# A change to a kernel

A Trainium2 kernel in Tile. Each change is traced through the code before it is run; then its result is given, and at the end why.

## The reference

~~~python
import math
import jax, jax.numpy as jnp
from jax import lax
import numpy as np
D_MODEL = 1024
BATCH = 1
SEQ = 1024
DEPTH = 1
CHUNK = 64
N_MIXERS = 2
EXPAND = 2
D_INNER = EXPAND * D_MODEL
SC_WIDTH = 3
SSD_HEAD_DIM = 64
SSD_HEADS = D_INNER // SSD_HEAD_DIM
SSD_GROUPS = 8
SSD_HPG = SSD_HEADS // SSD_GROUPS
SSD_STATE = 128
SSD_CONV = 4
SSD_XBC = D_INNER + 2 * SSD_GROUPS * SSD_STATE
SSD_IN = D_INNER + SSD_XBC + SSD_HEADS
N_SC_LAYERS = (DEPTH + N_MIXERS - 1) // N_MIXERS
N_SSD_LAYERS = DEPTH // N_MIXERS
EPS = 1e-6
kernel_name = "hybrid_shortconv_ssd_sandwich"
def rms_norm(x, g):
    xf = x.astype(jnp.float32)
    y = xf * lax.rsqrt(jnp.mean(xf * xf, axis=-1, keepdims=True) + EPS)
    return (y * g.astype(jnp.float32)).astype(x.dtype)
def causal_dwconv(u, w):
    width, ch = w.shape
    return lax.conv_general_dilated(
        u, w[:, None, :].astype(u.dtype), window_strides=(1,),
        padding=[(width - 1, 0)], dimension_numbers=("NWC", "WIO", "NWC"),
        feature_group_count=ch)
def short_conv_mixer(u, w_in, conv_w, w_out):
    z, bg, cg, v = jnp.split(u @ w_in.astype(u.dtype), 4, axis=-1)
    y = bg * causal_dwconv(cg * v, conv_w) * jax.nn.silu(z)
    return y @ w_out.astype(u.dtype)
def ssd_chunked(x, dt, a, bm, cm):
    bsz, seqlen = x.shape[0], x.shape[1]
    nc = seqlen // CHUNK
    x = x.astype(jnp.float32).reshape(bsz, nc, CHUNK, SSD_GROUPS, SSD_HPG, SSD_HEAD_DIM)
    dt = dt.reshape(bsz, nc, CHUNK, SSD_GROUPS, SSD_HPG)
    a = a.reshape(SSD_GROUPS, SSD_HPG)
    bm = bm.astype(jnp.float32).reshape(bsz, nc, CHUNK, SSD_GROUPS, SSD_STATE)
    cm = cm.astype(jnp.float32).reshape(bsz, nc, CHUNK, SSD_GROUPS, SSD_STATE)
    a_cum = jnp.cumsum(dt * a, axis=2)
    xdt = x * dt[..., None]
    ac = jnp.moveaxis(a_cum, 2, -1)
    seg = ac[..., :, None] - ac[..., None, :]
    mask = jnp.tril(jnp.ones((CHUNK, CHUNK), dtype=bool))
    decay = jnp.exp(jnp.where(mask, seg, -jnp.inf))
    cb = jnp.einsum("bclgn,bcsgn->bcgls", cm, bm)
    y_diag = jnp.einsum("bcgkls,bcsgkp->bclgkp", cb[:, :, :, None] * decay, xdt)
    decay_states = jnp.exp(a_cum[:, :, -1:] - a_cum)
    states = jnp.einsum("bclgn,bclgk,bclgkp->bcgkpn", bm, decay_states, xdt)
    chunk_decay = jnp.exp(a_cum[:, :, -1])
    def step(h, inp):
        s, d = inp
        return h * d[..., None, None] + s, h
    h0 = jnp.zeros((bsz, SSD_GROUPS, SSD_HPG, SSD_HEAD_DIM, SSD_STATE), jnp.float32)
    _, h_prev = lax.scan(step, h0, (jnp.moveaxis(states, 1, 0), jnp.moveaxis(chunk_decay, 1, 0)))
    h_prev = jnp.moveaxis(h_prev, 0, 1)
    y_off = jnp.einsum("bclgn,bcgkpn,bclgk->bclgkp", cm, h_prev, jnp.exp(a_cum))
    return (y_diag + y_off).reshape(bsz, seqlen, SSD_HEADS, SSD_HEAD_DIM)
def ssd_mixer(u, w_in, conv_w, conv_b, dt_bias, a_log, d_skip, norm_w, w_out):
    bsz, seqlen, _ = u.shape
    proj = u @ w_in.astype(u.dtype)
    z = proj[..., :D_INNER]
    xbc = proj[..., D_INNER:D_INNER + SSD_XBC]
    dt_raw = proj[..., D_INNER + SSD_XBC:]
    xbc = jax.nn.silu(causal_dwconv(xbc, conv_w) + conv_b.astype(u.dtype))
    gn = SSD_GROUPS * SSD_STATE
    xs = xbc[..., :D_INNER]
    bm = xbc[..., D_INNER:D_INNER + gn]
    cm = xbc[..., D_INNER + gn:]
    dt = jax.nn.softplus(dt_raw.astype(jnp.float32) + dt_bias.astype(jnp.float32))
    a = -jnp.exp(a_log.astype(jnp.float32))
    y = ssd_chunked(xs, dt, a, bm, cm)
    y = y + d_skip.astype(jnp.float32)[:, None] * xs.astype(jnp.float32).reshape(
        bsz, seqlen, SSD_HEADS, SSD_HEAD_DIM)
    yg = (y.reshape(bsz, seqlen, D_INNER) * jax.nn.silu(z.astype(jnp.float32)))
    yg = yg.reshape(bsz, seqlen, SSD_GROUPS, D_INNER // SSD_GROUPS)
    yg = yg * lax.rsqrt(jnp.mean(yg * yg, axis=-1, keepdims=True) + EPS)
    yg = yg.reshape(bsz, seqlen, D_INNER) * norm_w.astype(jnp.float32)
    return yg.astype(u.dtype) @ w_out.astype(u.dtype)
def setup_inputs(seed: int = 0) -> dict:
    key = jax.random.key(seed)
    ks = jax.random.split(key, 16)
    f32 = jnp.float32
    x = jax.random.normal(ks[0], (BATCH, SEQ, D_MODEL), f32)
    pre_norm = 1.0 + 0.02 * jax.random.normal(ks[1], (DEPTH, D_MODEL), f32)
    post_norm = 1.0 + 0.02 * jax.random.normal(ks[2], (DEPTH, D_MODEL), f32)
    sc_w_in = jax.random.normal(ks[3], (N_SC_LAYERS, D_MODEL, 4 * D_INNER), f32) * D_MODEL ** -0.5
    sc_conv_w = jax.random.normal(ks[4], (N_SC_LAYERS, SC_WIDTH, D_INNER), f32) * SC_WIDTH ** -0.5
    sc_w_out = jax.random.normal(ks[5], (N_SC_LAYERS, D_INNER, D_MODEL), f32) * D_INNER ** -0.5
    ssd_w_in = jax.random.normal(ks[6], (N_SSD_LAYERS, D_MODEL, SSD_IN), f32) * D_MODEL ** -0.5
    ssd_conv_w = jax.random.normal(ks[7], (N_SSD_LAYERS, SSD_CONV, SSD_XBC), f32) * SSD_CONV ** -0.5
    ssd_conv_b = 0.01 * jax.random.normal(ks[8], (N_SSD_LAYERS, SSD_XBC), f32)
    dt0 = jnp.exp(jax.random.uniform(ks[9], (N_SSD_LAYERS, SSD_HEADS), f32,
                                     math.log(1e-3), math.log(1e-1)))
    ssd_dt_bias = dt0 + jnp.log(-jnp.expm1(-dt0))
    ssd_a_log = jnp.log(jax.random.uniform(ks[10], (N_SSD_LAYERS, SSD_HEADS), f32, 1.0, 16.0))
    ssd_d_skip = 1.0 + 0.1 * jax.random.normal(ks[11], (N_SSD_LAYERS, SSD_HEADS), f32)
    ssd_norm = 1.0 + 0.02 * jax.random.normal(ks[12], (N_SSD_LAYERS, D_INNER), f32)
    ssd_w_out = jax.random.normal(ks[13], (N_SSD_LAYERS, D_INNER, D_MODEL), f32) * D_INNER ** -0.5
    return {"x": x, "pre_norm": pre_norm, "post_norm": post_norm,
            "sc_w_in": sc_w_in, "sc_conv_w": sc_conv_w, "sc_w_out": sc_w_out,
            "ssd_w_in": ssd_w_in, "ssd_conv_w": ssd_conv_w, "ssd_conv_b": ssd_conv_b,
            "ssd_dt_bias": ssd_dt_bias, "ssd_a_log": ssd_a_log, "ssd_d_skip": ssd_d_skip,
            "ssd_norm": ssd_norm, "ssd_w_out": ssd_w_out}
def reference(x, pre_norm, post_norm, sc_w_in, sc_conv_w, sc_w_out, ssd_w_in, ssd_conv_w,
              ssd_conv_b, ssd_dt_bias, ssd_a_log, ssd_d_skip, ssd_norm, ssd_w_out):
    h = x
    for i in range(DEPTH):
        u = rms_norm(h, pre_norm[i])
        j = i // N_MIXERS
        if i % N_MIXERS == 0:
            m = short_conv_mixer(u, sc_w_in[j], sc_conv_w[j], sc_w_out[j])
        else:
            m = ssd_mixer(u, ssd_w_in[j], ssd_conv_w[j], ssd_conv_b[j], ssd_dt_bias[j],
                          ssd_a_log[j], ssd_d_skip[j], ssd_norm[j], ssd_w_out[j])
        h = h + rms_norm(m, post_norm[i])
    return h
_drawn_inputs = setup_inputs
def setup_inputs(seed=0):
    import zlib
    import numpy as np
    out = dict(_drawn_inputs(seed))
    spreads = {}
    factors = {}
    for name, (base, spread) in spreads.items():
        noise = np.random.default_rng([zlib.crc32(name.encode()), seed]).standard_normal(out[name].shape)
        drawn = base * np.exp(spread * noise) if base else spread * noise
        out[name] = __import__('jax').numpy.asarray(drawn.astype(out[name].dtype))
    for name, factor in factors.items():
        out[name] = (out[name] * factor).astype(out[name].dtype)
    return out
~~~

## The kernel

This version passes the check below.

~~~python
from contextlib import ExitStack
import concourse.bass as bass
import concourse.tile as tile
from concourse import mybir
from concourse.masks import make_identity
from concourse._compat import with_exitstack
F32 = mybir.dt.float32
F32R = mybir.dt.float32r
BF16 = mybir.dt.bfloat16
AF = mybir.ActivationFunctionType
ALU = mybir.AluOpType
EPS = 1e-6
WARM = 14
@with_exitstack
def kernel_body(
    ctx: ExitStack,
    tc: tile.TileContext,
    x: bass.AP,
    pre_norm: bass.AP,
    post_norm: bass.AP,
    w_in: bass.AP,
    conv_w: bass.AP,
    w_out: bass.AP,
    out: bass.AP,
):
    nc = tc.nc
    P = 128
    _, L, D = x.shape
    CI = w_out.shape[1]
    NT = L // P
    NK = D // P
    NC = CI // P
    HB = 512
    NE = D // HB
    TAPS = conv_w.shape[1]
    KH = NK // 2
    TH = NT // 2
    Z, BG, CG, V = 0, 1, 2, 3
    assert L == 2 * HB and D == 2 * HB and NK == NT == 8
    xf = x.rearrange("b l d -> (b l) d")
    of = out.rearrange("b l d -> (b l) d")
    wiv = w_in[0].rearrange("(k p) n -> p k n", p=P)
    wov = w_out[0].rearrange("(c p) n -> p c n", p=P)
    const = ctx.enter_context(tc.tile_pool(name="const", bufs=1))
    small = ctx.enter_context(tc.tile_pool(name="small", bufs=2))
    up = ctx.enter_context(tc.tile_pool(name="up", bufs=7))
    wp = ctx.enter_context(tc.tile_pool(name="wp", bufs=3))
    raw = ctx.enter_context(tc.tile_pool(name="raw", bufs=3))
    psum = ctx.enter_context(tc.tile_pool(name="psum", bufs=8, space=bass.MemoryType.PSUM))
    dram = ctx.enter_context(tc.tile_pool(name="dram", bufs=1, space=bass.MemoryType.DRAM))
    ctx.enter_context(tc.manual_schedule())
    def bank(name):
        return psum.tile([P, HB], F32, tag="bank", name=name)
    def flat(t):
        return t.rearrange("p a b -> p (a b)")
    ident = const.tile([P, P], F32, tag="ident", name="ident")
    eps_t = const.tile([P, 1], F32, tag="eps_t", name="eps_t")
    cw = const.tile([P, TAPS * NC], F32, tag="cw", name="cw")
    CH = NC // 2
    SK = {"c": 0, "e": 1, "f": 2, "d": 3}
    TK = {"d": 0, "e": 1, "g": 2, "c": 3}
    y_d = dram.tile([P, NC, L], F32, tag="y_d", name="y_d")
    s_d = dram.tile([P, 4, CH, HB], F32, tag="s_d", name="s_d")
    t_d = dram.tile([P, 4, CH, HB], F32, tag="t_d", name="t_d")
    def rstd_start(ss, name, n=1):
        sd = small.tile([P, n], F32, tag=f"sd{n}", name=f"sd_{name}")
        nc.scalar.activation(sd, ss, AF.Sqrt, bias=eps_t)
        return sd, ss, name, n
    def rstd_finish(started):
        sd, ss, name, n = started
        def col(tag):
            return small.tile([P, n], F32, tag=f"{tag}{n}", name=f"{tag}_{name}")
        ve, r0, r2, nt, hr, rs = (col(tag) for tag in ("ve", "r0", "r2", "nt", "hr", "rs"))
        nc.vector.tensor_scalar(ve, ss, EPS, None, op0=ALU.add)
        nc.vector.reciprocal(r0, sd)
        nc.vector.tensor_mul(r2, r0, r0)
        nc.vector.tensor_scalar(hr, r0, -0.5, None, op0=ALU.mult)
        nc.vector.tensor_mul(nt, r2, ve)
        nc.vector.scalar_tensor_tensor(rs, nt, 3.0, hr, op0=ALU.subtract, op1=ALU.mult)
        return rs
    PAIRS = [(c, tys) for c in range(NC) for tys in ((CG, V), (Z, BG))]
    raws, sums, wt = {}, {}, {}
    def fetch(p, rows=(0, 1)):
        if p >= len(PAIRS):
            return
        c, tys = PAIRS[p]
        if p not in raws:
            raws[p] = raw.tile([P, 2, NK, P], F32, tag="raw", name=f"raw_{p}")
        for n in rows:
            c0 = tys[n] * CI + c * P
            nc.sync.dma_start(raws[p][:, n], wiv[:, :, c0 : c0 + P])
    def add_s(p, part):
        if p >= len(PAIRS):
            return
        r = raws[p]
        a11, a12, a21, a22 = (flat(r[:, n, k * KH : (k + 1) * KH]) for n in (0, 1) for k in (0, 1))
        if part == 0:
            sums[p] = raw.tile([P, 4, HB], F32, tag="sum", name=f"sum_{p}", bufs=1)
        s = sums[p]
        if part == 0:
            nc.gpsimd.tensor_add(s[:, 1], a21, a22)
            nc.gpsimd.tensor_sub(s[:, 0], s[:, 1], a11)
        else:
            nc.gpsimd.tensor_sub(s[:, 2], a11, a21)
            nc.gpsimd.tensor_sub(s[:, 3], a12, s[:, 0])
    def split(src, hi, lo):
        nc.scalar.copy(hi, src)
        nc.vector.tensor_sub(lo, src, hi.bitcast(F32))
    def split_w(p, part):
        if p >= len(PAIRS):
            return
        n = 2 * HB if part < 3 else HB
        tag = "w8" if part < 3 else "w4"
        t = wp.tile([P, 2, n], F32R, tag=tag, name=f"w{part}_{p}", bufs=3 if part < 3 else 2)
        if part == 0:
            src = flat(raws[p][:, 0])
        elif part == 3:
            src = flat(raws[p][:, 1, KH:])
        else:
            src = flat(sums[p][:, 2 * (part - 1) : 2 * part])
        split(src, t[:, 0], t[:, 1])
        wt[p, part] = t
    WHERE = {"a": (0, 0), "b": (0, HB), "c": (1, 0), "e": (1, HB), "d": (2, 0), "f": (2, HB), "g": (3, 0)}
    ORDER = "abcedfg"
    UH, UL = {}, {}
    def new_u(i):
        u = up.tile([P, 2, KH, HB], F32R, tag="u", name=f"u_{i}")
        UH[i], UL[i] = u[:, 0], u[:, 1]
    for i in ORDER[:-1]:
        new_u(i)
    banks = {}
    def product(p, i, ks=None):
        part, off = WHERE[i]
        w = wt[p, part]
        which = {"b": "y", "e": "v", "f": "v"}.get(i, "x")
        first = i in "abe"
        if first and (p, which) not in banks:
            banks[p, which] = bank(f"p{which}_{p}")
        ps = banks[p, which]
        for k in range(KH) if ks is None else ks:
            hi = w[:, 0, off + k * P : off + (k + 1) * P]
            lo = w[:, 1, off + k * P : off + (k + 1) * P]
            last = k == KH - 1
            nc.tensor.matmul(ps, lo, UH[i][:, k], start=first and k == 0, stop=False, skip_group_check=True)
            nc.tensor.matmul(ps, hi, UL[i][:, k], start=False, stop=False, skip_group_check=True)
            nc.tensor.matmul(ps, hi, UH[i][:, k], start=False, stop=last, skip_group_check=True)
    sn, cvs = {}, {}
    def snap(p, i):
        t = snp.tile([P, HB], F32, tag="sn", name=f"sn{i}_{p}", bufs=5)
        nc.scalar.copy(t, banks[p, "v" if i == "e" else "x"])
        sn[p, i] = t
    def tap(c, j):
        i = j * NC + c
        return cw[:, i : i + 1]
    def after(p, i):
        c = p // 2
        x_, v_ = banks[p, "x"], banks.get((p, "v"))
        if i in "ace":
            snap(p, i)
        if i == "b":
            t = sn[p, "a"]
            nc.vector.tensor_add(t, banks[p, "y"], t)
            if p % 2:
                nc.scalar.activation(t, t, AF.Silu)
        elif i == "d":
            t = sn[p, "e"]
            nc.vector.tensor_add(t, x_, t)
            if p % 2:
                nc.gpsimd.tensor_mul(t, t, cvs[c][:, HB:])
        elif i == "f":
            t = sn[p, "c"]
            nc.vector.tensor_add(t, v_, t)
            if p % 2:
                nc.scalar.activation(t, t, AF.Silu)
                nc.gpsimd.tensor_mul(cvs[c][:, HB:], t, sn[p, "e"])
            else:
                nc.gpsimd.tensor_mul(gpad[:, TAPS - 1 + HB :], t, sn[p, "e"])
        elif i == "g":
            if p % 2:
                cv = cvs[c][:, :HB]
                nc.vector.tensor_mul(cv, x_, cv)
                nc.vector.tensor_mul(cv, cv, sn[p, "a"])
                y_done(c, cvs.pop(c))
            else:
                nc.vector.tensor_mul(gpad[:, TAPS - 1 : TAPS - 1 + HB], x_, sn[p, "a"])
                conv(c)
    ys = {}
    def fetch_ys(c):
        ys[c] = raw.tile([P, 4, HB], F32, tag="raw", name=f"ys_{c}")
        nc.sync.dma_start(flat(ys[c][:, :2]), y_d[:, c - CH])
    def y_done(c, cv):
        nc.sync.dma_start(y_d[:, c], cv)
        a, b = cv[:, :HB], cv[:, HB:]
        if c < CH:
            ys[c] = raw.tile([P, 4, HB], F32, tag="raw", name=f"ys_{c}")
            nc.vector.tensor_sub(ys[c][:, 0], a, b)
            nc.sync.dma_start(s_d[:, SK["d"], c], ys.pop(c)[:, 0])
        else:
            t = ys.pop(c)
            nc.vector.tensor_add(t[:, 1], t[:, 1], b)
            nc.vector.tensor_sub(t[:, 0], t[:, 1], t[:, 0])
            nc.vector.tensor_sub(t[:, 2], a, t[:, 0])
            nc.sync.dma_start(s_d[:, :3, c - CH], t[:, :3])
    ts = {}
    def fetch_t(j):
        ts[j] = raw.tile([P, 4, HB], F32, tag="raw", name=f"t_{j}")
        nc.sync.dma_start(ts[j].rearrange("p (k e) d -> p k (e d)", k=2), wov[:, j :: CH])
    def add_t(j):
        t = ts.pop(j)
        nc.vector.tensor_sub(t[:, 1], t[:, 1], t[:, 0])
        nc.vector.tensor_sub(t[:, 3], t[:, 3], t[:, 1])
        nc.vector.tensor_sub(t[:, 0], t[:, 3], t[:, 0])
        nc.vector.tensor_sub(t[:, 2], t[:, 2], t[:, 3])
        nc.sync.dma_start(t_d[:, :, j], t)
    idle = small.tile([P, P], F32, tag="idle", name="idle", bufs=1)
    nc.vector.memset(idle, 0.0)
    nc.gpsimd.memset(eps_t, EPS)
    make_identity(nc, ident)
    mixed = ExitStack()
    snp = mixed.enter_context(tc.tile_pool(name="snp", bufs=1, reuse_waits="tile"))
    head = ExitStack()
    hp = head.enter_context(tc.tile_pool(name="head", bufs=1, reuse_waits="tile"))
    xa = hp.tile([P, TH, D], F32, tag="xa", name="xa")
    bt = flat(xa).rearrange("p (q k l) -> p q k l", q=2, k=KH)
    xb = up.tile([P, TH, D], F32, tag="u", name="xb")
    xs = [xa[:, t] for t in range(TH)] + [xb[:, t] for t in range(TH)]
    rows = wp.tile([P, 2 + TH, P], F32, tag="w4", name="rows", bufs=2)
    grow, cw_rows = rows[:NK, 0], rows[: TAPS * NC, 1]
    junk = wp.tile([P, D], F32, tag="w4", name="junk", bufs=2)
    sq = small.tile([P, NT], F32, tag="sq", name="sq", bufs=1)
    gcol = small.tile([P, NK], F32, tag="gcol", name="gcol", bufs=1)
    dg = rows[:, 2:]
    def load_x(t):
        nc.sync.dma_start(xs[t], xf[t * P : (t + 1) * P, :])
    nc.scalar.dma_start(grow, pre_norm.rearrange("a (k p) -> (a k) p", p=P))
    for t in range(TH):
        load_x(t)
    fetch(0)
    for t in range(TH, NT):
        load_x(t)
    fetch(1)
    nc.sync.dma_start(cw_rows, conv_w[0].rearrange("t (c p) -> (t c) p", p=P))
    fetch(2)
    warm = small.tile([P, 1], F32, tag="sd1", name="warm")
    nc.scalar.activation(warm, eps_t, AF.Sqrt)
    pw = bank("pw")
    def stir(n):
        for _ in range(n):
            nc.tensor.matmul(pw[:, :P], idle, idle, start=True, stop=True, skip_group_check=True)
    def square(t):
        nc.scalar.activation(junk, xs[t], AF.Square, scale=D ** -0.5, accum_out=sq[:, t : t + 1])
    def square_v(t):
        nc.vector.scalar_tensor_tensor(
            flat(UL["e"][:, :2]), xs[t], 1.0 / D, xs[t], op0=ALU.mult, op1=ALU.mult, accum_out=sq[:, t : t + 1]
        )
    def pre_rstd(ts):
        return rstd_finish(rstd_start(sq[:, ts[0] : ts[-1] + 1], f"pre{ts[0]}", len(ts)))
    pk = {}
    def turn(k, t):
        if (k, t // TH) not in pk:
            pk[k, t // TH] = bank(f"pk_{k}_{t // TH}")
        dst = pk[k, t // TH][:, t % TH * P : (t % TH + 1) * P]
        src = xs[t][:, k * P : (k + 1) * P]
        if t < TH:
            nc.tensor.matmul(dst, src, dg[:, t], start=True, stop=True, skip_group_check=True)
        else:
            nc.tensor.transpose(dst, src, ident)
    def col(k):
        return xb[:, :, k * P : (k + 1) * P]
    def by_tile(a):
        return a.rearrange("p (t l) -> p t l", t=TH)
    def high(i, kk, src, k):
        nc.scalar.activation(UH[i][:, kk], src, AF.Copy, scale=gcol[:, k : k + 1])
    def low(i, kk, src, k):
        nc.vector.scalar_tensor_tensor(
            UL[i][:, kk], src, gcol[:, k : k + 1], UH[i][:, kk].bitcast(F32), op0=ALU.mult, op1=ALU.subtract
        )
    plain_w = {}
    def tile_plain(p, n):
        if (p, n) == (1, 1):
            plain_w[p, n] = raw.tile([P, 2, D], F32R, tag="sum", name=f"wn{n}_{p}", bufs=1)
        else:
            plain_w[p, n] = wp.tile([P, 2, D], F32R, tag="w8", name=f"wn{n}_{p}", bufs=3)
    def high_plain(p, n):
        tile_plain(p, n)
        nc.scalar.copy(plain_w[p, n][:, 0], flat(raws[p][:, n]))
    def low_plain(p, n):
        t = plain_w[p, n]
        nc.vector.tensor_sub(t[:, 1], flat(raws[p][:, n]), t[:, 0].bitcast(F32))
    def plain(p, n, half, part, kks=range(4)):
        i = "abef"[2 * half + part]
        if (p, n, half) not in banks:
            banks[p, n, half] = bank(f"pp_{p}_{n}_{half}")
        ps, w = banks[p, n, half], plain_w[p, n]
        for kk in kks:
            k = part * KH + kk
            hi, lo = (w[:, h, k * P : (k + 1) * P] for h in (0, 1))
            nc.tensor.matmul(ps, hi, UH[i][:, kk], start=part == 0 and kk == 0, stop=False, skip_group_check=True)
            nc.tensor.matmul(ps, hi, UL[i][:, kk], start=False, stop=False, skip_group_check=True)
            nc.tensor.matmul(ps, lo, UH[i][:, kk], start=False, stop=kk == KH - 1, skip_group_check=True)
    def plain_snap(p, n):
        t = snp.tile([P, HB], F32, tag="sn", name=f"sp{n}_{p}", bufs=5)
        nc.scalar.copy(t, banks[p, n, 0])
        sn[p, n] = t
    def plain_add(p, n):
        nc.vector.tensor_add(sn[p, n], banks[p, n, 1], sn[p, n])
    def rebuild(q, js=(0, 1)):
        for j in js:
            ks = slice(2 * j, 2 * j + 2)
            i = "ab"[q]
            nc.vector.tensor_add(bt[:, q, ks], UH[i][:, ks].bitcast(F32), UL[i][:, ks].bitcast(F32))
    stir(WARM)
    for t in range(TH):
        square(t)
        rs = pre_rstd([t])
        nc.vector.tensor_scalar(dg[:, t], ident, rs, None, op0=ALU.mult)
        for k in range(NK - 1 if t < 2 else KH):
            turn(k, t)
        if t == 0:
            pg = pw[:, P : P + NK]
            nc.tensor.transpose(pg, grow, ident[:NK, :NK])
        if t == 1:
            nc.vector.tensor_copy(gcol, pg)
            stir(2)
    high_plain(0, 0)
    low_plain(0, 0)
    def read_k(k):
        i, kk = "ab"[k // KH], k % KH
        high(i, kk, pk[k, 0], k)
        low(i, kk, pk[k, 0], k)
    for k in range(KH):
        read_k(k)
    high_plain(0, 1)
    low_plain(0, 1)
    for k in range(KH):
        plain(0, 0, 0, 0, [k])
        for t in (2, 3) if k < KH - 1 else range(TH):
            turn(k + KH, t)
    read_k(4)
    plain_snap(0, 0)
    plain(0, 1, 0, 0)
    for k in (5, 6, 7):
        read_k(k)
    plain_snap(0, 1)
    plain(0, 0, 0, 1)
    plain(0, 1, 0, 1)
    high_plain(1, 0)
    rebuild(0, [0])
    square(TH)
    square_v(TH + 1)
    low_plain(1, 0)
    square(TH + 2)
    square_v(TH + 3)
    rs2 = pre_rstd(list(range(TH, NT)))
    high_plain(1, 1)
    for j in range(TH):
        x2 = xs[TH + j]
        if j % 2:
            nc.vector.tensor_scalar(x2, x2, rs2[:, j : j + 1], None, op0=ALU.mult)
        else:
            nc.scalar.activation(x2, x2, AF.Copy, scale=rs2[:, j : j + 1])
    low_plain(1, 1)
    rebuild(0, [1])
    def turn2(kk):
        for k in (kk, kk + KH):
            for t in range(TH, NT):
                turn(k, t)
    def second(kk):
        t1, t2 = col(kk), col(kk + KH)
        p12, p22 = pk[kk, 1], pk[kk + KH, 1]
        g1, g2 = gcol[:, kk : kk + 1], gcol[:, kk + KH : kk + KH + 1]
        nc.vector.scalar_tensor_tensor(t1, by_tile(p12), g1, by_tile(bt[:, 0, kk]), op0=ALU.mult, op1=ALU.subtract)
        high("f", kk, p22, kk + KH)
        nc.vector.scalar_tensor_tensor(t2, by_tile(p22), g2, t1, op0=ALU.mult, op1=ALU.subtract)
        nc.scalar.copy(by_tile(UH["e"][:, kk]), t1)
        low("f", kk, p22, kk + KH)
        nc.vector.tensor_sub(by_tile(UL["e"][:, kk]), t1, by_tile(UH["e"][:, kk]).bitcast(F32))
    for kk, (n, part) in enumerate(((0, 0), (1, 0), (0, 1), (1, 1))):
        plain(1, n, 0, part)
        turn2(kk)
        second(kk)
        if part == 0:
            plain_snap(1, n)
    def cols4(q, j):
        ks = slice((q * KH + 2 * j) * P, (q * KH + 2 * j + 2) * P)
        return xb[:, :, ks].rearrange("p t (k l) -> p k t l", k=2)
    def halves(a, j):
        return a[:, 2 * j : 2 * j + 2].rearrange("p k (t l) -> p k t l", t=TH)
    def t_split(i, src):
        for j in range(2):
            hi, lo = (halves(u[i], j) for u in (UH, UL))
            nc.scalar.copy(hi, src(j))
            nc.vector.tensor_sub(lo, src(j), hi.bitcast(F32))
    def t_sub(q):
        for j in range(2):
            b, t2 = halves(bt[:, q], j), cols4(1, j)
            if q == 0:
                nc.vector.tensor_sub(b, t2, b)
            else:
                nc.vector.tensor_sub(b, b, t2)
    for kks in ((0, 1, 2), (3,)):
        for n in (0, 1):
            plain(1, n, 1, 0, kks)
    for n in (0, 1):
        plain(1, n, 1, 1)
    t_split("c", lambda j: cols4(1, j))
    t_sub(0)
    t_split("d", lambda j: halves(bt[:, 0], j))
    plain_add(1, 0)
    rebuild(1)
    plain_add(1, 1)
    t_sub(1)
    new_u("g")
    add_s(2, 0)
    split_w(2, 0)
    t_split("g", lambda j: halves(bt[:, 1], j))
    pc = bank("pcw")
    nc.tensor.transpose(pc[:, : TAPS * NC], cw_rows, ident[: TAPS * NC, : TAPS * NC])
    nc.scalar.copy(cw, pc[:, : TAPS * NC])
    head.close()
    tmp = mixed.enter_context(tc.tile_pool(name="tmp", bufs=1, reuse_waits="tile"))
    gpad = tmp.tile([P, TAPS - 1 + L], F32, tag="gpad", name="gpad")
    nc.vector.memset(gpad[:, : TAPS - 1], 0.0)
    fetch(3)
    for n in (0, 1):
        for part in (0, 1):
            plain(0, n, 1, part)
    add_s(2, 1)
    split_w(2, 3)
    split_w(2, 1)
    split_w(2, 2)
    plain_add(0, 0)
    plain_add(0, 1)
    def conv(c):
        cv = tmp.tile([P, L], F32, tag="cv", name=f"cv_{c}", bufs=2)
        nc.scalar.activation(cv, gpad[:, :L], AF.Copy, scale=tap(c, 0))
        for j in range(1, TAPS):
            nc.vector.scalar_tensor_tensor(
                cv, gpad[:, j : j + L], tap(c, j), cv, op0=ALU.mult, op1=ALU.add
            )
        cvs[c] = cv
    def first_chunk(i):
        if i == "b":
            g = gpad[:, TAPS - 1 : TAPS - 1 + HB]
            nc.scalar.copy(g, banks[0, 0, 0])
            nc.vector.tensor_mul(g, banks[0, 1, 0], g)
            nc.vector.tensor_mul(gpad[:, TAPS - 1 + HB :], sn[0, 0], sn[0, 1])
        elif i == "c":
            conv(0)
        elif i == "e":
            cv, z = cvs.pop(0), banks[1, 0, 0]
            nc.scalar.activation(z, z, AF.Silu)
            nc.scalar.activation(sn[1, 0], sn[1, 0], AF.Silu)
            nc.vector.tensor_mul(cv[:, :HB], banks[1, 1, 0], cv[:, :HB])
            nc.vector.tensor_mul(cv[:, :HB], z, cv[:, :HB])
            nc.gpsimd.tensor_mul(cv[:, HB:], cv[:, HB:], sn[1, 1])
            nc.gpsimd.tensor_mul(cv[:, HB:], cv[:, HB:], sn[1, 0])
            y_done(0, cv)
    OUT = [(i, h) for i in "adbcefg" for h in (0, 1)]
    UNITS = [(side, i, h) for i, h in OUT for side in "uy"]
    CQ = CH // 2
    fetched, OP = [], {}
    def fetch_unit():
        n = len(fetched)
        if n >= len(UNITS):
            return
        side, i, h = UNITS[n]
        js = slice(h * CQ, (h + 1) * CQ)
        far = slice(CH + h * CQ, CH + (h + 1) * CQ)
        if side == "u":
            plain_u = {"a": wov[:, js, :HB], "b": wov[:, far, :HB], "f": wov[:, far, HB:]}
            src = plain_u[i] if i in plain_u else t_d[:, TK[i], js]
        else:
            plain_y = {"a": y_d[:, js, :HB], "b": y_d[:, far, :HB], "g": y_d[:, far, HB:]}
            src = plain_y[i] if i in plain_y else s_d[:, SK[i], js]
        tag, bufs = ("sum", 1) if n % 4 == 3 else ("raw", 3)
        r = raw.tile([P, CQ, HB], F32, tag=tag, name=f"r{side}_{i}{h}", bufs=bufs)
        nc.sync.dma_start(r, src)
        fetched.append(r)
    def split_unit():
        n = len(OP)
        if n >= len(UNITS):
            return
        side, i, h = UNITS[n]
        t = up.tile([P, 2, CQ, HB], F32R, tag="u", name=f"o{side}_{i}{h}")
        for q in (slice(0, CQ // 2), slice(CQ // 2, CQ)):
            split(flat(fetched[n][:, q]), flat(t[:, 0, q]), flat(t[:, 1, q]))
        OP[side, i, h] = t
    END = len(PAIRS) - 1
    T0 = 4
    for p in range(2, len(PAIRS)):
        c, odd = p // 2, p % 2
        k = p - T0
        for i in ORDER:
            if odd and i == "f" and c >= CH:
                fetch_ys(c)
            product(p, i)
            after(p, i)
            if p == 2:
                first_chunk(i)
            q = p + 1
            if i == "a" and p < END:
                add_s(q, 0)
                if p + 2 <= END:
                    fetch(p + 2)
            if p == END - 1 and i in "ac":
                fetch_unit()
            if p == END:
                split_unit()
                fetch_unit()
            elif i == "b":
                split_w(q, 0)
                add_s(q, 1)
            elif i == "e":
                split_w(q, 1)
                if 0 <= k < 2 * CH:
                    if odd:
                        add_t(k // 2)
                    else:
                        fetch_t(k // 2)
            elif i == "f":
                split_w(q, 2)
            elif i == "g":
                split_w(q, 3)
    mixed.close()
    p2 = ctx.enter_context(tc.tile_pool(name="p2", bufs=1, reuse_waits="tile"))
    fetch_unit()
    gpost = wp.tile([P, D], F32, tag="w4", name="gpost", bufs=2)
    nc.sync.dma_start(gpost, post_norm.broadcast_to([P, D]))
    xr = wp.tile([P, 2, D], F32, tag="w8", name="xr", bufs=3)
    acc = p2.tile([P, 3, TH, HB], F32, tag="acc", name="acc")
    c22 = wp.tile([P, TH, HB], F32, tag="w8", name="c22", bufs=3)
    jk = [p2.tile([P, HB], BF16, tag="jk", name="jk")]
    so = small.tile([P, NT, NE], F32, tag="so", name="so", bufs=1)
    P_, Q_, C11 = (acc[:, j] for j in range(3))
    ob = {}
    def out_mm(i, h, q):
        first = h == 0 and i != "f"
        which = "v" if i in "ef" else i
        if (which, q) not in ob:
            ob[which, q] = bank(f"po_{which}{q}")
        ps, u, y = ob[which, q], OP["u", i, h], OP["y", i, h]
        for k in range(CQ):
            hi, lo = (y[:, z, k, q * P : (q + 1) * P] for z in (0, 1))
            last = h == 1 and k == CQ - 1
            nc.tensor.matmul(ps, lo, u[:, 0, k], start=first and k == 0, stop=False, skip_group_check=True)
            nc.tensor.matmul(ps, hi, u[:, 1, k], start=False, stop=False, skip_group_check=True)
            nc.tensor.matmul(ps, hi, u[:, 0, k], start=False, stop=last, skip_group_check=True)
    def halves_of(t):
        q = t % TH
        return (C11[:, q], P_[:, q]) if t < TH else (Q_[:, q], c22[:, q])
    def norm_square(t, e):
        nc.scalar.activation(jk[0], halves_of(t)[e], AF.Square, scale=D ** -0.5, accum_out=so[:, t, e : e + 1])
    def load_res(t):
        nc.sync.dma_start(xr[:, t % 2], xf[t * P : (t + 1) * P, :])
    def store(t, e, src):
        nc.sync.dma_start(of[t * P : (t + 1) * P, e * HB : (e + 1) * HB], src)
    def finish(t):
        ss = small.tile([P, 1], F32, tag="ss", name=f"ss_{t}")
        nc.vector.tensor_add(ss, so[:, t, 0:1], so[:, t, 1:2])
        rs = rstd_finish(rstd_start(ss, f"post{t}"))
        for e, o in enumerate(halves_of(t)):
            es = slice(e * HB, (e + 1) * HB)
            nc.vector.scalar_tensor_tensor(o, o, rs, gpost[:, es], op0=ALU.mult, op1=ALU.mult)
            nc.gpsimd.tensor_add(o, o, xr[:, t % 2, es])
            store(t, e, o)
    def finish_last(t):
        ss = small.tile([P, 1], F32, tag="ss", name=f"ss_{t}")
        early, late = halves_of(t)[1], halves_of(t)[0]
        nc.vector.tensor_add(ss, so[:, t, 0:1], so[:, t, 1:2])
        started = rstd_start(ss, f"post{t}")
        nc.vector.tensor_mul(late, late, gpost[:, :HB])
        rs = rstd_finish(started)
        for e, o in ((0, late), (1, early)):
            es = slice(e * HB, (e + 1) * HB)
            nc.vector.scalar_tensor_tensor(o, o, rs, xr[:, t % 2, es], op0=ALU.mult, op1=ALU.add)
            store(t, e, o)
    def combine(i, q):
        ps = ob["v" if i in "ef" else i, q]
        if i == "a":
            nc.scalar.copy(P_[:, q], ps)
        elif i == "d":
            nc.vector.tensor_add(Q_[:, q], ps, P_[:, q])
        elif i == "b":
            nc.vector.tensor_add(C11[:, q], ps, P_[:, q])
            norm_square(q, 0)
        elif i == "c":
            nc.vector.tensor_add(P_[:, q], ps, P_[:, q])
            nc.vector.tensor_add(Q_[:, q], ps, Q_[:, q])
        elif i == "e":
            nc.vector.tensor_add(c22[:, q], ps, Q_[:, q])
            norm_square(q + TH, 1)
            if q == TH - 1:
                nc.vector.tensor_mul(c22[:, q], c22[:, q], gpost[:, HB:])
        elif i == "f":
            nc.vector.tensor_add(P_[:, q], ps, P_[:, q])
            norm_square(q, 1)
            finish(q)
            load_res(q + 2)
        else:
            nc.vector.tensor_add(Q_[:, q], ps, Q_[:, q])
            norm_square(q + TH, 0)
            if q < TH - 1:
                finish(q + TH)
                if q + TH + 2 < NT:
                    load_res(q + TH + 2)
            else:
                finish_last(q + TH)
    for n, (i, h) in enumerate(OUT[:-2]):
        if (i, h) == ("f", 0):
            load_res(0)
            load_res(1)
        for q in range(TH):
            out_mm(i, h, q)
        if n > 0:
            for _ in "uy":
                split_unit()
                fetch_unit()
        if h == 1:
            for q in range(TH):
                combine(i, q)
    split_unit()
    for q in range(TH):
        for h in (0, 1):
            out_mm("g", h, q)
        combine("g", q)
_INS = ["x", "pre_norm", "post_norm", "sc_w_in", "sc_conv_w", "sc_w_out"]
def kernel(**inputs):
    import numpy as np
    import concourse.bacc as bacc
    from concourse.bass_utils import run_bass_kernel_spmd
    nc = bacc.Bacc("TRN2", target_bir_lowering=False, num_devices=1)
    arrays, args = {}, []
    for name in _INS:
        a = np.ascontiguousarray(inputs[name])
        arrays[f"in_{name}"] = a
        args.append(
            nc.dram_tensor(f"in_{name}", a.shape, mybir.dt.from_np(a.dtype), kind="ExternalInput").ap()
        )
    shape = arrays["in_x"].shape
    args.append(nc.dram_tensor("out_0", shape, F32, kind="ExternalOutput").ap())
    with tile.TileContext(nc) as tc:
        kernel_body(tc, *args)
    r = run_bass_kernel_spmd(nc, [arrays], core_ids=[0])
    return r.results[0]["out_0"]
~~~

## The check

Each version is built for the chip and then run in the instruction-level simulator with its race detector on. The run must end, and the outputs must be finite and agree with the reference within bounds. A version can fail by a data race, a semaphore race, a deadlock, NaN or inf, wrong values, a read of memory that it has not written, or a refusal by the build. The simulator fills memory that was never written with NaN and refuses most reads of bytes that still belong to an earlier tile. Tile gives a tile its slot at its first write; tiles of one tag take their slots in the order in which the code first writes them, while other ready work may be reordered; a deadlock over slots is found when the kernel is built.

## Change 1, to the kernel above

~~~diff
--- before.py
+++ after.py
@@ -66,12 +66,12 @@
         sd = small.tile([P, n], F32, tag=f"sd{n}", name=f"sd_{name}")
         nc.scalar.activation(sd, ss, AF.Sqrt, bias=eps_t)
         return sd, ss, name, n
-    def rstd_finish(started):
+    def rstd_finish(started, more=EPS):
         sd, ss, name, n = started
         def col(tag):
             return small.tile([P, n], F32, tag=f"{tag}{n}", name=f"{tag}_{name}")
         ve, r0, r2, nt, hr, rs = (col(tag) for tag in ("ve", "r0", "r2", "nt", "hr", "rs"))
-        nc.vector.tensor_scalar(ve, ss, EPS, None, op0=ALU.add)
+        nc.vector.tensor_scalar(ve, ss, more, None, op0=ALU.add)
         nc.vector.reciprocal(r0, sd)
         nc.vector.tensor_mul(r2, r0, r0)
         nc.vector.tensor_scalar(hr, r0, -0.5, None, op0=ALU.mult)
@@ -184,33 +184,36 @@
             else:
                 nc.vector.tensor_mul(gpad[:, TAPS - 1 : TAPS - 1 + HB], x_, sn[p, "a"])
                 conv(c)
-    ys = {}
-    def fetch_ys(c):
-        ys[c] = raw.tile([P, 4, HB], F32, tag="raw", name=f"ys_{c}")
-        nc.sync.dma_start(flat(ys[c][:, :2]), y_d[:, c - CH])
+    done = {}
     def y_done(c, cv):
         nc.sync.dma_start(y_d[:, c], cv)
-        a, b = cv[:, :HB], cv[:, HB:]
+        done[c] = cv
+    def fetch_s(c):
+        if c >= CH:
+            done[c] = done[c], raw.tile([P, 4, HB], F32, tag="raw", name=f"s_{c}")
+            nc.sync.dma_start(flat(done[c][1][:, :2]), y_d[:, c - CH])
+    def add_y(c):
         if c < CH:
-            ys[c] = raw.tile([P, 4, HB], F32, tag="raw", name=f"ys_{c}")
-            nc.vector.tensor_sub(ys[c][:, 0], a, b)
-            nc.sync.dma_start(s_d[:, SK["d"], c], ys.pop(c)[:, 0])
-        else:
-            t = ys.pop(c)
-            nc.vector.tensor_add(t[:, 1], t[:, 1], b)
+            cv = done.pop(c)
+            t = tmp.tile([P, HB], F32, tag="s3", name=f"s3_{c}")
+            nc.vector.tensor_sub(t, cv[:, :HB], cv[:, HB:])
+            nc.sync.dma_start(s_d[:, SK["d"], c], t)
+        else:
+            cv, t = done.pop(c)
+            nc.vector.tensor_add(t[:, 1], t[:, 1], cv[:, HB:])
             nc.vector.tensor_sub(t[:, 0], t[:, 1], t[:, 0])
-            nc.vector.tensor_sub(t[:, 2], a, t[:, 0])
+            nc.vector.tensor_sub(t[:, 2], cv[:, :HB], t[:, 0])
             nc.sync.dma_start(s_d[:, :3, c - CH], t[:, :3])
     ts = {}
     def fetch_t(j):
         ts[j] = raw.tile([P, 4, HB], F32, tag="raw", name=f"t_{j}")
         nc.sync.dma_start(ts[j].rearrange("p (k e) d -> p k (e d)", k=2), wov[:, j :: CH])
-    def add_t(j):
+    def add_t(j, eng):
         t = ts.pop(j)
-        nc.vector.tensor_sub(t[:, 1], t[:, 1], t[:, 0])
-        nc.vector.tensor_sub(t[:, 3], t[:, 3], t[:, 1])
-        nc.vector.tensor_sub(t[:, 0], t[:, 3], t[:, 0])
-        nc.vector.tensor_sub(t[:, 2], t[:, 2], t[:, 3])
+        eng.tensor_sub(t[:, 1], t[:, 1], t[:, 0])
+        eng.tensor_sub(t[:, 3], t[:, 3], t[:, 1])
+        eng.tensor_sub(t[:, 0], t[:, 3], t[:, 0])
+        eng.tensor_sub(t[:, 2], t[:, 2], t[:, 3])
         nc.sync.dma_start(t_d[:, :, j], t)
     idle = small.tile([P, P], F32, tag="idle", name="idle", bufs=1)
     nc.vector.memset(idle, 0.0)
@@ -487,23 +490,24 @@
             split(flat(fetched[n][:, q]), flat(t[:, 0, q]), flat(t[:, 1, q]))
         OP[side, i, h] = t
     END = len(PAIRS) - 1
-    T0 = 4
+    TODO = {p: p // 2 - 2 for p in range(4, 4 + 2 * CH - 2, 2)}
+    TODO[2 * CH + 1] = CH - 1
     for p in range(2, len(PAIRS)):
-        c, odd = p // 2, p % 2
-        k = p - T0
+        q, prev = p + 1, p // 2 - 1
         for i in ORDER:
-            if odd and i == "f" and c >= CH:
-                fetch_ys(c)
             product(p, i)
             after(p, i)
             if p == 2:
                 first_chunk(i)
-            q = p + 1
             if i == "a" and p < END:
                 add_s(q, 0)
+                if p in TODO:
+                    fetch_t(TODO[p])
                 if p + 2 <= END:
                     fetch(p + 2)
-            if p == END - 1 and i in "ac":
+                if p % 2 == 0 and p > 2:
+                    fetch_s(prev)
+            if p == END - 1 and i in "cd":
                 fetch_unit()
             if p == END:
                 split_unit()
@@ -511,17 +515,18 @@
             elif i == "b":
                 split_w(q, 0)
                 add_s(q, 1)
+                if p in TODO:
+                    add_t(TODO[p], nc.gpsimd if p % 2 else nc.vector)
+                if p % 2 == 0 and p > 2:
+                    add_y(prev)
             elif i == "e":
                 split_w(q, 1)
-                if 0 <= k < 2 * CH:
-                    if odd:
-                        add_t(k // 2)
-                    else:
-                        fetch_t(k // 2)
             elif i == "f":
                 split_w(q, 2)
             elif i == "g":
                 split_w(q, 3)
+    fetch_s(NC - 1)
+    add_y(NC - 1)
     mixed.close()
     p2 = ctx.enter_context(tc.tile_pool(name="p2", bufs=1, reuse_waits="tile"))
     fetch_unit()
@@ -555,26 +560,36 @@
         nc.sync.dma_start(xr[:, t % 2], xf[t * P : (t + 1) * P, :])
     def store(t, e, src):
         nc.sync.dma_start(of[t * P : (t + 1) * P, e * HB : (e + 1) * HB], src)
+    def weigh(t):
+        e = t < TH
+        o = halves_of(t)[1 - e]
+        nc.vector.tensor_mul(o, o, gpost[:, (1 - e) * HB : (2 - e) * HB])
     def finish(t):
-        ss = small.tile([P, 1], F32, tag="ss", name=f"ss_{t}")
-        nc.vector.tensor_add(ss, so[:, t, 0:1], so[:, t, 1:2])
-        rs = rstd_finish(rstd_start(ss, f"post{t}"))
-        for e, o in enumerate(halves_of(t)):
-            es = slice(e * HB, (e + 1) * HB)
-            nc.vector.scalar_tensor_tensor(o, o, rs, gpost[:, es], op0=ALU.mult, op1=ALU.mult)
-            nc.gpsimd.tensor_add(o, o, xr[:, t % 2, es])
-            store(t, e, o)
-    def finish_last(t):
-        ss = small.tile([P, 1], F32, tag="ss", name=f"ss_{t}")
-        early, late = halves_of(t)[1], halves_of(t)[0]
-        nc.vector.tensor_add(ss, so[:, t, 0:1], so[:, t, 1:2])
-        started = rstd_start(ss, f"post{t}")
-        nc.vector.tensor_mul(late, late, gpost[:, :HB])
-        rs = rstd_finish(started)
-        for e, o in ((0, late), (1, early)):
-            es = slice(e * HB, (e + 1) * HB)
-            nc.vector.scalar_tensor_tensor(o, o, rs, xr[:, t % 2, es], op0=ALU.mult, op1=ALU.add)
-            store(t, e, o)
+        early = 0 if t < TH else 1
+        late, rest = 1 - early, t < NT - 1
+        o, r = halves_of(t), xr[:, t % 2].rearrange("p (e d) -> p e d", e=NE)
+        gl = gpost[:, late * HB : (late + 1) * HB]
+        ss, sl = sums_of[t], so[:, t, late : late + 1]
+        sd = small.tile([P, 1], F32, tag="sd1", name=f"sd_post{t}")
+        nc.scalar.activation(sd, sl, AF.Sqrt, bias=ss)
+        if not rest:
+            nc.vector.tensor_mul(o[late], o[late], gl)
+        rs = rstd_finish((sd, sl, f"post{t}", 1), ss)
+        if rest:
+            nc.vector.scalar_tensor_tensor(o[late], o[late], rs, gl, op0=ALU.mult, op1=ALU.mult)
+            nc.gpsimd.tensor_add(o[late], o[late], r[:, late])
+        else:
+            nc.vector.scalar_tensor_tensor(o[late], o[late], rs, r[:, late], op0=ALU.mult, op1=ALU.add)
+            store(t, late, o[late])
+        nc.vector.scalar_tensor_tensor(o[early], o[early], rs, r[:, early], op0=ALU.mult, op1=ALU.add)
+        store(t, early, o[early])
+        if rest:
+            store(t, late, o[late])
+    sums_of = {}
+    def start_sum(t, e):
+        ss = small.tile([P, 1], F32, tag="ss", name=f"ss_{t}", bufs=NT)
+        nc.vector.tensor_scalar(ss, so[:, t, e : e + 1], EPS, None, op0=ALU.add)
+        sums_of[t] = ss
     def combine(i, q):
         ps = ob["v" if i in "ef" else i, q]
         if i == "a":
@@ -584,28 +599,26 @@
         elif i == "b":
             nc.vector.tensor_add(C11[:, q], ps, P_[:, q])
             norm_square(q, 0)
+            weigh(q)
+            start_sum(q, 0)
         elif i == "c":
             nc.vector.tensor_add(P_[:, q], ps, P_[:, q])
             nc.vector.tensor_add(Q_[:, q], ps, Q_[:, q])
         elif i == "e":
             nc.vector.tensor_add(c22[:, q], ps, Q_[:, q])
             norm_square(q + TH, 1)
-            if q == TH - 1:
-                nc.vector.tensor_mul(c22[:, q], c22[:, q], gpost[:, HB:])
+            weigh(q + TH)
+            start_sum(q + TH, 1)
         elif i == "f":
             nc.vector.tensor_add(P_[:, q], ps, P_[:, q])
             norm_square(q, 1)
-            finish(q)
-            load_res(q + 2)
         else:
             nc.vector.tensor_add(Q_[:, q], ps, Q_[:, q])
             norm_square(q + TH, 0)
-            if q < TH - 1:
-                finish(q + TH)
-                if q + TH + 2 < NT:
-                    load_res(q + TH + 2)
-            else:
-                finish_last(q + TH)
+    def finish_row(t):
+        finish(t)
+        if t + 2 < NT:
+            load_res(t + 2)
     for n, (i, h) in enumerate(OUT[:-2]):
         if (i, h) == ("f", 0):
             load_res(0)
@@ -619,11 +632,14 @@
         if h == 1:
             for q in range(TH):
                 combine(i, q)
-    split_unit()
+                if i == "f" and q > 0:
+                    finish_row(q - 1)
+    finish_row(TH - 1)
     for q in range(TH):
         for h in (0, 1):
             out_mm("g", h, q)
         combine("g", q)
+        finish_row(q + TH)
 _INS = ["x", "pre_norm", "post_norm", "sc_w_in", "sc_conv_w", "sc_w_out"]
 def kernel(**inputs):
     import numpy as np
~~~

### Trace

1. The diff, in order.
   - `rstd_finish` gains `more=EPS`, the addend for `ve`. It may now be a `[P,1]` tile.
   - `fetch_ys` goes. `y_done` keeps only the `y_d` store and `done[c] = cv`. `fetch_s` uses tag `raw`. `add_y` uses a new tag `s3` in `tmp` and writes `s_d`.
   - `add_t` takes an engine.
   - The main loop gets `TODO`, moved calls of `fetch_t`, `add_t`, `fetch_s` and `add_y`, and early units at "cd". A tail `fetch_s(NC - 1)`, `add_y(NC - 1)` follows.
   - The output side gets `weigh`, `start_sum` (tag `ss`, 8 bufs), a rewritten `finish`, and `finish_row`. One `split_unit()` before the last loop is removed.

2. `rstd_finish`: is `more` legal and equal in value? `start_sum` gives ss = so_early + EPS. The activation computes sqrt(so_late + ss), with bias as a `[P,1]` operand. `ve` = so_late + ss, a pointer scalar in fp32 SBUF. Both equal mean plus EPS, as before. This closes on the arithmetic.

3. `add_t(j, eng)`: GpSimd gets SBUF tiles only, and the DMA to `t_d` follows as a tracked reader. `TODO` is p = 4, 6, ..., 16 giving j = 0..6, plus p = 17 giving j = 7. All eight columns of `t_d` are written. At p = 4, `fetch_t(0)` runs at "a" and `add_t(0)` at "b". The last is at 17, on GpSimd. The first `t_d` read is unit 4 at p = 31, later than all of them.

4. Can the three `raw` slots lock?
   - p = 4: raw_5 is live, t_0 takes one, raw_6 the third. t_0 ends with its DMA after "b". At p = 5, raw_7 needs one slot besides raw_6, and one is free.
   - p = 18: raw_19, raw_20 and s_8 make three. s_8 ends at "b".
   - p = 30: raw_31 and s_14 are live at "a". Unit 0 comes at "c" and unit 1 at "d", after `add_y(14)` has released s_14.
   - Tail: units 0..6 are split and units 7 (tag `sum`) and 8 are pending. s_15 takes one slot and unit 9 another, so three `raw` slots suffice.
   No needed release stands behind its own waiter on these trips.

5. `cv` has two buffers. `cv_1` is created at p = 2 "g" and read by `add_y(1)` at p = 4 "b". `cv_2` comes at p = 4 "g" and `cv_3` at p = 6 "g". So the longer life fits. Space in `tmp`: gpad 4104 + cv 8192 + s3 2048 = 14344 bytes, below the 16384 bytes of the closed `xa`. The six additional `ss` columns are tiny.

6. Who writes `s_d`? Its consumers are `s_d[:, SK[i], js]` with js = 0:4 and 4:8. Slots c, e, f (0..2) come from `add_y(c)` with c >= 8, by `s_d[:, :3, c - CH]`. Slot d (3) comes from `add_y(c)` with c < 8, by `nc.sync.dma_start(s_d[:, SK["d"], c], t)`. Which c does the loop give?
   - The guard is `if p % 2 == 0 and p > 2`, with prev = p // 2 - 1.
   - First trip p = 4: prev = 1.
   - Middle trip p = 16: prev = 7, the last of the first half.
   - p = 18: prev = 8, where `fetch_s` gives the pair that `add_y` unpacks.
   - Last trip p = 30: prev = 14.
   - Tail: 15.
   The calls cover 1..15. Is 0 supplied elsewhere?

7. Chunk 0 is finished in `first_chunk("e")` at p = 2 by `y_done(0, cv)`. The old `y_done` itself subtracted the halves and stored `s_d[:, 3, 0]`. The new one only stores `y_d[:, 0]` and sets `done[0]`. p = 2 is excluded from `add_y`, and no other call names 0. `done[0]` is never popped. `fetch_s(8)` reads `y_d[:, 0]`, not `done[0]`, and `add_y(8)` writes only slots 0..2 of column 0. So `s_d[:, 3, 0, :]`, 512 floats on each of 128 partitions, has no writer.

8. Is it read? UNITS start u a0, y a0, u a1, y a1, u d0, y d0. Unit 5 is ("y", "d", 0), with `src = s_d[:, SK["d"], 0:4]`. `fetched` has two entries before p = 31, so unit 5 is fetched there at its fourth letter, "e". The DMA reads column 0 of slot 3. Unit 5 is later split by `split` into hi and lo for `out_mm("d", 0, q)`, which feeds `Q_` and from it both lower quadrants, so every one of the last 512 output rows depends on it. The tile `s_d` as a whole has writers, so a whole-tile check at build need not stop it. The bytes themselves hold only the simulator's NaN fill.

9. Units: splits are 7 at p = 31 plus 22 calls in the output loop, against 28 units. The 28th falls on the first split of n = 11. The removed `split_unit()` returned at its guard, so nothing is lost.

10. Output side. For t < 4, `weigh` scales C11 by gpost[:, :HB] after `norm_square(q, 0)`. For t >= 4 it scales c22 by gpost[:, HB:] after the square of half 1. Neither half is used as a partial sum afterwards. `finish(t)` multiplies the late half by rs and gl and adds the residual. The early half gets rs and the residual. The values match the reference.

11. `xr` rows: loads 0 and 1 come before f. `finish_row(0..2)` runs in the f loop and loads 2, 3, 4. `finish_row(3)` loads 5, and rows 4 and 5 load 6 and 7. Each load follows the reader of the same half, and Tile tracks the write after read. Closed.

12. Weighing. The slot rotation, the longer `cv` life and the output reorder all hold. One fault is certain on every schedule: column 0 of slot d in `s_d` loses its only writer when the work leaves `y_done`, while unit 5 still reads it at p = 31. The expected first failure is that read of DRAM bytes never written. If the tool only notices the fill value, it would appear as NaN in the same data.

Verdict before the run: it reads memory that it has not written, or goes out of bounds (chance of passing: 3 in 100).

### Result

The version produced NaN or inf.

~~~text
NonfiniteError: s_d_81 has 65536 nan elements, 25%
~~~

## Trying a fix

Steps 7 and 8 found this fault. The `s_d` operand of unit 5 holds 128 x 4 x 512 = 262144 elements; column 0 of slot 3 is 128 x 512 = 65536 of them, the 25% in the message. `add_y(0)` must supply them after `y_done(0, cv)`.

~~~diff
--- before.py
+++ after.py
@@ -460,4 +460,5 @@
             nc.gpsimd.tensor_mul(cv[:, HB:], cv[:, HB:], sn[1, 0])
             y_done(0, cv)
+            add_y(0)
     OUT = [(i, h) for i in "adbcefg" for h in (0, 1)]
     UNITS = [(side, i, h) for i, h in OUT for side in "uy"]
~~~

`add_y(0)` pops `done[0]`, subtracts the halves and stores slot 3 of column 0, so `add_y` covers chunks 0 to 15 once each. It reads `cv_0` at p = 2 "e", before `cv_2` needs that buffer at p = 4 "g". The single `s3` slot is next written at p = 4 "b", after this store in program order. No slot is added. A race or slot fault hidden behind the NaN remains the main risk, and a small one. Chance of passing: 92 in 100.

The patched version passed the check.

The pass confirms that the missing `add_y(0)` was the only fault the check met; the patched version was not run on a chip. This cures the fault, since column 0 of slot 3 regains its writer. It gives up the delayed subtraction for chunk 0, which stays right behind its `y_done`. A call of `add_y(0)` in the main loop at p = 2, after letter "f", would be another place.

## Why change 1 failed

The deciding rule comes from the check, which fills memory that was never written with NaN: every byte of a float DRAM tensor that a DMA loads must be written before that load. Before the change `y_done` protected these lines, because finishing any chunk below `CH`, the specially handled first one included, also stored its slot 3 column. By the code a chip is harmed too: leftover DRAM data enters `Q_` and the last 512 output rows (not run).

The trace in hindsight. The cause was right; the form put first was not. Steps 6 and 7 decide it, and a recount confirms them: p = 4, 6, ..., 30 gives 1 to 14, and the tail gives 15. Step 8 has the right unit and the right NaN fill.

Step 12 named the right read but put the wrong form first where it says "The expected first failure is that read of DRAM bytes never written". The run reported non-finite values in `s_d`, which the step named only as its second possibility.

The pass of the patched version settles under the simulator what steps 4, 5, 9, 10 and 11 argued: slots, `cv` life, the dropped `split_unit()`, and the output reorder.

To carry over. When work moves out of a completion function into a loop with its own guard, list the indices for which the old function ran, including the specially handled first chunk, and check that the new calls cover each one before its consumer reads it.
